# A change to a kernel

A Trainium2 kernel in raw Bass. Each change is traced through the code before it is run; then its result is given, and at the end why.

## The inputs

From the reference program:

~~~python
D_MODEL = 1024
BATCH = 1
SEQ = 512
DEPTH = 2
N_MIXERS = 2
CHUNK = 128
GMLP_WIDTH = D_MODEL
GMLP_GROUPS = 8
GMLP_GROUP_DIM = GMLP_WIDTH // GMLP_GROUPS
RWKV_HEAD = 64
RWKV_HEADS = D_MODEL // RWKV_HEAD
DECAY_LORA = 64
AAA_LORA = 64
MV_LORA = 32
GATE_LORA = 160
D_FF = 4 * D_MODEL
N_A = (DEPTH + 1) // 2
N_B = DEPTH // 2
N_VRES = max(N_B - 1, 0)
ALPHA = (2.0 * DEPTH) ** 0.25
BETA = (8.0 * DEPTH) ** -0.25
LN_EPS = 1e-5
GN_EPS = 64e-5
kernel_name = 'hybrid_gmlp_rwkv7_deepnorm_trunk'
~~~

The reference program's inputs, by name, type and shape:

~~~text
x: float32 [1, 512, 1024]
ln1_g: float32 [2, 1024]
ln1_b: float32 [2, 1024]
ln2_g: float32 [2, 1024]
ln2_b: float32 [2, 1024]
ffn_w1: float32 [2, 1024, 4096]
ffn_w2: float32 [2, 4096, 1024]
gm_w_in: float32 [1, 1024, 2048]
gm_vn_g: float32 [1, 1024]
gm_vn_b: float32 [1, 1024]
gm_ws: float32 [1, 8, 128, 128]
gm_bs: float32 [1, 8, 128]
gm_w_out: float32 [1, 1024, 1024]
rw_mu: float32 [1, 6, 1024]
rw_w_rkv: float32 [1, 3, 1024, 1024]
rw_w0: float32 [1, 1024]
rw_w1: float32 [1, 1024, 64]
rw_w2: float32 [1, 64, 1024]
rw_a0: float32 [1, 1024]
rw_a1: float32 [1, 1024, 64]
rw_a2: float32 [1, 64, 1024]
rw_g1: float32 [1, 1024, 160]
rw_g2: float32 [1, 160, 1024]
rw_k_k: float32 [1, 1024]
rw_k_a: float32 [1, 1024]
rw_r_k: float32 [1, 16, 64]
rw_gn_g: float32 [1, 1024]
rw_gn_b: float32 [1, 1024]
rw_w_o: float32 [1, 1024, 1024]
rw_v0: float32 [0, 1024]
rw_v1: float32 [0, 1024, 32]
rw_v2: float32 [0, 32, 1024]
~~~

## The kernel

This version passes the check below. Parts that the changes do not touch are left out, as marked.

~~~python
import math
from contextlib import ExitStack
import concourse.bass as bass
from concourse import mybir
P = 128
SLOTS = 4
LN_EPS = 1e-5
GN_EPS = 64e-5
BASE = 8
LEVELS = (8, 16, 32, 64)
ALU = mybir.AluOpType
ACT = mybir.ActivationFunctionType
# ... lines 13 to 30 left out
def trunk(nc, x, ln1_g, ln1_b, ln2_g, ln2_b, ffn_w1, ffn_w2, gm_w_in, gm_vn_g, gm_vn_b, gm_ws, gm_bs,
          gm_w_out, rw_mu, rw_w_rkv, rw_w0, rw_w1, rw_w2, rw_a0, rw_a1, rw_a2, rw_g1, rw_g2, rw_k_k,
          rw_k_a, rw_r_k, rw_gn_g, rw_gn_b, rw_w_o, out):
    _, S, D = x.shape
    depth, _, FF = ffn_w1.shape
    GROUPS = gm_ws.shape[1]
    TT, KT, FT = S // P, D // P, FF // P
    ALPHA = (2.0 * depth) ** 0.25
    HALF = D // 2
    HEADS, N = rw_r_k.shape[1:]
    LORA, GLORA = rw_w1.shape[2], rw_g1.shape[2]
# ... lines 42 to 45 left out
    assert (S, D, HALF) == (512, 1024, 512) and GROUPS == KT and HH * N == HALF
# ... lines 47 to 52 left out
    stream = [("v", "rows", KT, rows(gm_w_in[0], D)), ("u", "columns", KT, columns(gm_w_in[0][:, 0:D])),
              ("gm_out", "rows", KT, rows(gm_w_out[0])),
              ("up0", "columns", FT, columns(ffn_w1[0])), ("down0", "rows", FT, rows(ffn_w2[0])),
              ("key", "rows", KT, rows(rw_w_rkv[0, 1])), ("receptance", "rows", KT, rows(rw_w_rkv[0, 0])),
              ("value", "rows", KT, rows(rw_w_rkv[0, 2])), ("rw_out", "rows", KT, rows(rw_w_o[0])),
              ("up1", "columns", FT, columns(ffn_w1[1])), ("down1", "rows", FT, rows(ffn_w2[1]))]
# ... lines 59 to 61 left out
    first_slab, first_act, at, act_at = {}, {}, 0, 0
    for name, kind, count, _ in stream:
        first_slab[name] = at
        at += count
        if kind == "rows":
            first_act[name] = act_at
            act_at += count
    with ExitStack() as ctx:
# ... lines 70 to 85 left out
        a_hi = sb("a_hi", [P, SLOTS, S], F32R)
# ... lines 87 to 92 left out
        big = sb("big", [P, FT, S])
# ... lines 94 to 100 left out
        v_tok = sb("v_tok", [P, TT, D], at=place["big"])
        uT = sb("uT", [P, KT, S], at=place["big"] + 16384)
        gatedT = sb("gatedT", [P, KT, S], at=place["big"] + 32768)
        ws_in = sb("ws_in", [P, GROUPS, P], at=place["big"] + 49152)
        wsT = sb("wsT", [P, GROUPS, P], at=place["big"] + 53248)
        bs_all = sb("bs_all", [P, GROUPS, P], at=place["big"] + 57344)
# ... lines 107 to 114 left out
        cursor[:] = place["big"] + (FT * S - 4 * D) * 4, place["gains"]
        k_k, k_a, r_k = (over(name, [P, D]) for name in ("k_k", "k_a", "r_k"))
# ... lines 117 to 122 left out
        cursor[:] = place["xT_hi"], place["k_k"]
        lw1 = over("lw1", [P, KT, LORA])
        la1 = over("la1", [P, KT, LORA])
        lg1 = over("lg1", [P, KT, GLORA])
        lw2 = over("lw2", [LORA + 1, D])
        la2 = over("la2", [LORA + 1, D])
        lg2 = over("lg2", [P, D])
        lg2b = over("lg2b", [GLORA - P, D])
        assert cursor[0] <= place["big"]
        low_w = over("low_w", [LORA + 1, S])
        low_a = over("low_a", [LORA + 1, S])
        low_g = over("low_g", [P, S])
        low_gb = over("low_gb", [GLORA - P, S])
# ... lines 136 to 139 left out
        cursor[:] = place["xT_hi"], place["k_k"]
# ... lines 141 to 167 left out
        yT = sb("yT", [P, KT, S], at=place["big"])
        gn = sb("gn", [P, 2, D], at=place["gains"])
# ... lines 170 to 189 left out
        bank = [ctx.enter_context(nc.psum_tensor(f"bank{b}", [P, S], F32)) for b in range(8)]
        raw_in = [sem(f"raw_in{j}") for j in range(SLOTS)]
        w_hi_ready, w_lo_ready, slab_used = sem("w_hi_ready"), sem("w_lo_ready"), sem("slab_used")
        a_hi_ready, a_lo_ready = sem("a_hi_ready"), sem("a_lo_ready")
        tile_summed = sem("tile_summed")
        bank_read = sem("bank_read")
# ... lines 196 to 200 left out
        var_ready, std_ready, x_ready, v_ready = sem("var_ready"), sem("std_ready"), sem("x_ready"), sem("v_ready")
        mixed, gated = sem("mixed"), sem("gated")
        dve_done, pool_done = sem("dve_done"), sem("pool_done")
        stored = sem("stored")
        lora_in, rw_in, gn_in = sem("lora_in"), sem("rw_in"), sem("gn_in")
        lora_mixed, lora_used, lora_summed, low_ready = sem("lora_mixed"), sem("lora_used"), sem("lora_summed"), sem("low_ready")
# ... lines 207 to 230 left out
        def steps(engine, iteration):
            iteration(Step(0, 0), None, Step(0, 1))
            with engine.Fori(0, (STEPS - 2) // 2) as i:
# ... lines 234 to 238 left out
        def _(sp):
            sp.dma_start(x_tok[:], x[0].rearrange("(t p) n -> p t n", p=P)).then_inc(x_in, 16)
            def load(name, source, i, j):
                n0 = first_slab[name]
                if n0 + j >= SLOTS or not isinstance(i, int) or i > 0:
                    sp.wait_ge(w_lo_ready, i * SLOTS + (n0 + j - SLOTS + 1))
                dst = raw[:, j, :]
                if dict((s[0], s[1]) for s in stream)[name] == "columns":
                    dst = dst.rearrange("p (k c) -> p k c", c=P)
                sp.dma_start(dst, source(i * SLOTS + j)).then_inc(raw_in[j], 16)
            def load_early(t, half):
                sp.dma_start(early[:, half, :, :],
                             proj[0:4, t, :, half * HALF:(half + 1) * HALF].rearrange("u p n -> p u n")
                             ).then_inc(early_in[half], 16)
            def load_late(t, half):
                sp.dma_start(late[:, half, :, :],
                             proj[4:6, t, :, half * HALF:(half + 1) * HALF].rearrange("u p n -> p u n")
                             ).then_inc(late_in[half], 16)
            for name, _, count, source in stream:
                if count == KT:
                    for i in range(count // SLOTS):
                        for j in range(SLOTS):
                            if (name, i, j) == ("rw_out", 0, 1):
                                for z in range(2):
                                    sp.wait_ge(stage_out[z], 16 * 5 * TT // 2)
                                load_early(0, 0)
                                load_early(0, 1)
                                for z in range(2):
                                    sp.wait_ge(stage_out[z], 16 * 6 * TT // 2)
                                load_late(0, 0)
                                load_late(0, 1)
                                with sp.Fori(1, TT) as t:
                                    for half in range(2):
                                        sp.wait_ge(bonus_ready, t * 2 + (half - 1))
                                        load_early(t, half)
                                        sp.wait_ge(late_used, t * 2 + (half - 1))
# ... lines 275 to 282 stand in the diff
            sp.dma_start(out[0].rearrange("(t p) n -> p t n", p=P), x_tok[:]).then_inc(stored, 16)
            sp.wait_ge(stored, 16)
        @block.gpsimd
        def _(pool):
            nc.gpsimd.memset(ident[:], 0.0).then_inc(pool_done, 1)
            pool.wait_ge(pool_done, 1)
            nc.gpsimd.affine_select(out=ident[:], in_=ident[:], compare_op=ALU.not_equal, fill=1.0, base=0,
                                    pattern=[[-1, P]], channel_multiplier=1).then_inc(ident_ready, 1)
            pool.wait_ge(ws_arrived, 16)
            nc.gpsimd.affine_select(out=ws_in[:], in_=ws_in[:], compare_op=ALU.is_ge, fill=0.0, base=0,
                                    pattern=[[0, GROUPS], [-1, P]], channel_multiplier=1).then_inc(ws_masked, 1)
            def low_weights(i, j):
                pool.wait_ge(w_hi_ready, i * SLOTS + (j + 1))
                nc.gpsimd.tensor_tensor(w_lo[:, j, :], raw[:, j, :], w_hi[:, j, :].bitcast(F32),
                                        ALU.subtract).then_inc(w_lo_ready, 1)
            def low_groups(first, end):
                with pool.Fori(first, end) as i:
                    for j in range(SLOTS):
                        low_weights(i, j)
            low_groups(0, first_slab["key"] // SLOTS)
            pool.wait_ge(squared, FT + 2)
# ... lines 304 to 331 left out
            low_groups(first_slab["key"] // SLOTS, first_slab["rw_out"] // SLOTS)
            pool.wait_ge(gn_in, 32)
            pool.wait_ge(rw_in, 48)
# ... lines 335 to 346 left out
            def scale_k(n):
                now, gain = early[:, n.half], k_a[:, n.half * HALF:(n.half + 1) * HALF]
# ... lines 349 to 357 left out
            def bonus_terms(n):
# ... lines 359 to 364 left out
                nc.gpsimd.tensor_tensor(rk[:], rk[:], r_k[:, col], ALU.mult).then_inc(rk_ready, 1)
            def finish(s):
# ... lines 367 to 380 left out
                link(3, nc.gpsimd.tensor_tensor(yc[:], yc[:], gn[:, 0, col], ALU.mult))
                link(4, nc.gpsimd.tensor_tensor(yc[:], yc[:], gn[:, 1, col], ALU.add))
# ... lines 383 to 396 left out
            pool.wait_ge(a_lo_ready, first_act["value"] + KT)
            scale_k(Step(0, 0))
            pool.wait_ge(slab_used, first_slab["rw_out"])
# ... lines 400 to 402 left out
            low_groups(first_slab["rw_out"] // SLOTS, SLABS // SLOTS)
        @block.scalar
        def _(act):
            nc.scalar.dma_start(ws_in[:], gm_ws[0].rearrange("g t s -> t g s")).then_inc(ws_arrived, 16)
            nc.scalar.dma_start(mu_rows[:], rw_mu[0].rearrange("m (k p) -> (m k) p", p=P)).then_inc(mu_in, 16)
            nc.scalar.dma_start(bs_all[:], gm_bs.partition_broadcast(P).rearrange("p a g t -> p (a g) t")
                                ).then_inc(bs_arrived, 16)
            def load_gains(q, g, b):
                if q:
                    act.wait_ge(x_ready if q > 1 else v_ready, max(q - 1, 1) * TT)
                nc.scalar.dma_start(gains[:, 0, :], g.partition_broadcast(P).rearrange("p a n -> p (a n)")
                                    ).then_inc(gains_in, 16)
                nc.scalar.dma_start(gains[:, 1, :], b.partition_broadcast(P).rearrange("p a n -> p (a n)")
                                    ).then_inc(gains_in, 16)
            def round_weights(i, j, n0):
                n0, j = n0 + j // SLOTS * SLOTS, j % SLOTS
                act.wait_ge(raw_in[j], i * 16 + 16 * (n0 // SLOTS + 1))
                if not isinstance(i, int) or n0 + i * SLOTS >= SLOTS:
                    act.wait_ge(slab_used, i * SLOTS + (n0 + j - SLOTS + 1))
                nc.scalar.activation(w_hi[:, j, :], raw[:, j, :], ACT.Copy).then_inc(w_hi_ready, 1)
            AHEAD = 2
            def ahead(i, j, n0):
# ... lines 425 to 443 stand in the diff
                for j in range(AHEAD, SLOTS):
                    ahead(count // SLOTS - 1, j, first_slab[name])
            def turned(times, t, rounded=False):
                for h in range(2):
                    b = 2 * t + h
                    act.wait_ge(x_turned, times * 2 * TT + b + 1)
                    dst = (xT_hi[:, 4 * h:4 * h + 4, t * P:(t + 1) * P] if rounded
                           else xT[:, 4 * h:4 * h + 4, PAD + t * P:PAD + (t + 1) * P])
                    nc.scalar.activation(dst, bank[b][:].rearrange("p (k t) -> p k t", t=P), ACT.Copy
                                         ).then_inc(xT_ready, 1)
            def std_of(norm, t):
                act.wait_ge(var_ready, norm * TT + t + 1)
                nc.scalar.activation(std[:], mean_var[:, 1:2], ACT.Sqrt).then_inc(std_ready, 1)
            def finish_norm(name, count, norm, times, rounded=False):
                for t in range(TT):
                    if t == TT - 1:
                        next_weights(name, count)
# ... lines 461 to 464 left out
                if rounded:
                    for j in range(SLOTS - AHEAD, SLOTS):
                        round_weights(count // SLOTS, j, first_slab[name])
# ... lines 468 to 475 left out
            for h in range(2):
                act.wait_ge(wsT_summed, h + 1)
                nc.scalar.activation(wsT[:, 4 * h:4 * h + 4, :], bank[6 + h][:].rearrange("p (g t) -> p g t", t=P),
                                     ACT.Copy).then_inc(wsT_ready, 1)
            act.wait_ge(mu_turned, 1)
            nc.scalar.activation(mu[:].rearrange("p m k -> p (m k)"), bank[5][:, 0:6 * KT], ACT.Copy
                                 ).then_inc(mu_ready, 1)
            act.wait_ge(xT_ready, 2 * TT)
            row_product("v", KT, lambda k: xT[:, k, PAD:])
            for t in range(TT):
                if t < TT - 1:
                    act.wait_ge(tile_summed, t + 1)
                else:
                    next_weights("v", KT)
                    act.wait_ge(slab_used, first_slab["u"])
                for h in range(2):
                    nc.scalar.activation(v_tok[:, t, h * HALF:(h + 1) * HALF], bank[2 * t + h][:], ACT.Gelu
                                         ).then_inc(v_read, 1)
            for f in range(KT):
                n0 = first_slab["u"]
                ahead(f // SLOTS, f % SLOTS, n0)
                if f in (1, 2, 3, 4):
                    std_of(0, f - 1)
                act.wait_ge(slab_used, n0 + f + 1)
                nc.scalar.activation(uT[:, f, :], bank[f % SLOTS][:], ACT.Gelu).then_inc(bank_read, 1)
# ... lines 501 to 515 stand in the diff
                    if layer or not (isinstance(i, int) and i == 0 and j < 2):
                        act.wait_ge(squared, i * SLOTS + (FT * layer + j + 1))
                    nc.scalar.activation(relu[:, j % 2, :], bank[j][:], ACT.Relu).then_inc(bank_read, 1)
                    if further:
                        round_weights(i, j + SLOTS, n0)
                with act.Fori(0, FT // SLOTS - 1) as i:
                    for j in range(SLOTS):
# ... lines 523 to 547 stand in the diff
                    act.wait_ge(stage_out[z % 2], 16 * (z // 2))
                for h in range(2):
                    nc.scalar.activation(stage[:, z % 2, h * HALF:(h + 1) * HALF], bank[2 * t + h][:], function
                                         ).then_inc(proj_read, 1)
                act.wait_ge(proj_read, 2 * z + 2)
                nc.scalar.dma_start(proj[(SIG, AA, 4 + GG, KK, RR, 4 + VV)[u], t], stage[:, z % 2, :]).then_inc(stage_out[z % 2], 16)
            def square_kk(n):
                act.wait_ge(kk_scaled, n.nth(1, 1))
                nc.scalar.activation(scratch[:], kkn[:], ACT.Square).then_inc(kk_squared, 1)
            def norm_of(n):
                act.wait_ge(ss_ready, n.nth(1, 1))
                nc.scalar.activation(small[:, NORM, :], small[:, SQ, :], ACT.Sqrt).then_inc(norm_ready, 1)
            products = ("key", "receptance", "value")
            def left_operand(u, k):
                act.wait_ge(x_mixed, u * KT + k + 1)
                nc.scalar.activation(a_hi[:, k % SLOTS, :], mix[:, k % SLOTS, :], ACT.Copy).then_inc(a_hi_ready, 1)
            for u, function in enumerate((ACT.Sigmoid, ACT.Sigmoid, ACT.Copy)):
                for t in range(TT):
# ... lines 566 to 569 left out
            for u, name in enumerate(products):
                n0 = first_slab[name]
# ... lines 572 to 579 left out
                for t in range(TT):
                    if t < TT - 1:
                        act.wait_ge(tile_summed, row_products.index(name) * (TT - 1) + t + 1)
                    else:
# ... lines 584 to 586 left out
                        act.wait_ge(slab_used, n0 + KT)
                    projected(3 + u, t, ACT.Copy)
# ... lines 589 to 595 left out
            def copy_x(s):
                act.wait_ge(x_summed, s.nth(1, 1))
                nc.scalar.activation(xs[:], bank[4][:], ACT.Copy).then_inc(xs_ready, 1)
            def copy_u(s):
                act.wait_ge(u_summed, s.nth(1, 1))
                nc.scalar.activation(us[:], bank[5][:], ACT.Copy).then_inc(us_ready, 1)
# ... lines 602 to 607 left out
            def iteration(q, s, n):
                for p in range(PAIRS):
                    act.wait_ge(turned_summed, q.nth(PAIRS, p + 1))
                    nc.scalar.activation(turned4[:, q.half, p].rearrange("p a t -> p (a t)"), bank[4 + p][:],
                                         ACT.Copy).then_inc(turned_ready, 1)
                for z in range(STAGES):
                    if z in ON_ACT:
                        for g in range(2):
                            act.wait_ge(inv_summed, q.nth(2 * STAGES, 2 * z + g + 1))
                            nc.scalar.activation(inverse[q.half][z][3][:, 4 * g:4 * g + 4, :],
                                                 bank[2 * (z % 2) + g][:].rearrange("p (h t) -> p h t", t=P), ACT.Copy
# ... lines 619 to 633 left out
            for z in range(2):
                act.wait_ge(stage_out[z], 16 * 6 * TT // 2)
            steps(act, iteration)
            last_step = Step(0, STEPS - 1)
            copy_x(last_step)
            copy_u(last_step)
            square_y(last_step)
            std_y(last_step)
            act.wait_ge(late_used, STEPS)
            next_weights("value", KT)
            load_gains(3, ln1_g[1:2], ln1_b[1:2])
            for t in range(TT):
                for h in range(2):
                    act.wait_ge(y_turned, 2 * t + h + 1)
                    nc.scalar.activation(yT[:, 4 * h:4 * h + 4, t * P:(t + 1) * P],
                                         bank[2 * t + h][:].rearrange("p (k t) -> p k t", t=P), ACT.Copy
                                         ).then_inc(yT_ready, 1)
            act.wait_ge(yT_ready, 2 * TT)
# ... lines 652 to 658 stand in the diff
            done = Tally(dve_done)
            def then(instruction):
                dve.wait_ge(dve_done, done.inc(instruction))
            then(nc.vector.memset(xT[:, :, 0:PAD], 0.0))
            then(nc.vector.memset(relu[:], 0.0))
            nc.vector.memset(stats[:, 0, :], 0.0).then_inc(squared, 1)
            nc.vector.memset(stats[:, 1, :], 0.0).then_inc(squared, 1)
            def low_of(i, j, m0, source):
                dve.wait_ge(a_hi_ready, i * SLOTS + (m0 + j + 1))
                nc.vector.tensor_tensor(a_lo[:, j, :], source(i * SLOTS + j), a_hi[:, j, :].bitcast(F32),
                                        ALU.subtract).then_inc(a_lo_ready, 1)
            def groups(count, body):
                if count == KT:
                    for i in range(count // SLOTS):
                        for j in range(SLOTS):
                            body(i, j)
                else:
                    with dve.Fori(0, count // SLOTS) as i:
                        for j in range(SLOTS):
                            body(i, j)
# ... lines 679 to 691 left out
            def residual_norm(name, which, times, split=True):
                dve.wait_ge(gains_in, 32 * (which + 2))
                product = [s[0] for s in stream if s[1] == "rows"].index(name)
                for t in range(TT):
                    if t < TT - 1:
                        dve.wait_ge(tile_summed, product * (TT - 1) + t + 1)
                    else:
                        dve.wait_ge(slab_used, first_slab[name] + dict((s[0], s[2]) for s in stream)[name])
# ... lines 700 to 704 left out
                    normalise(x_tok[:, t, :], (which + 1) * TT + t, x_ready)
# ... lines 706 to 715 left out
                    nc.vector.tensor_tensor(xT_lo[:, k, t * P:(t + 1) * P],
                                            bank[2 * t + h][:].rearrange("p (k t) -> p k t", t=P),
                                            xT_hi[:, k, t * P:(t + 1) * P].bitcast(F32), ALU.subtract
                                            ).then_inc(xT_split, 1)
            def split_x(t, times):
                dve.wait_ge(xT_ready, times * 2 * TT + 2 * (t + 1))
                here = slice(t * P, (t + 1) * P)
                src = xT[:, :, PAD + t * P:PAD + (t + 1) * P]
                then(nc.vector.tensor_copy(xT_hi[:, :, here], src))
                for h in range(2):
                    k = slice(4 * h, 4 * h + 4)
                    nc.vector.tensor_tensor(xT_lo[:, k, here], src[:, k, :], xT_hi[:, k, here].bitcast(F32),
                                            ALU.subtract).then_inc(xT_split, 1)
            for t in range(TT):
                split_x(t, 0)
            groups(KT, lambda i, j: low_of(i, j, first_act["v"], lambda k: xT[:, k, PAD:]))
            dve.wait_ge(gains_in, 32)
            for t in range(TT):
# ... lines 734 to 739 stand in the diff
                dve.wait_ge(bank_read, g + 1)
                nc.vector.tensor_tensor(chunk, bank[4 + g % 4][:].rearrange("p (c t) -> p c t", t=P),
                                        bs_all[:, g:g + 1, :].broadcast_to([P, TT, P]), ALU.add
                                        ).then_inc(gated, 1)
# ... lines 744 to 758 stand in the diff
            nc.vector.memset(low_a[LORA:LORA + 1, :], 1.0).then_inc(ones_ready, 1)
            dve.wait_ge(mu_ready, 1)
            dve.wait_ge(xT_ready, 3 * 2 * TT)
            R_MIX, W_MIX, K_MIX, V_MIX, A_MIX, G_MIX = range(6)
            def mix_into(dst, k, m):
                return nc.vector.scalar_tensor_tensor(dst, xxT[:, k, :], mu[:, m, k:k + 1], xT[:, k, PAD:],
                                                      ALU.mult, ALU.add)
            for k in range(KT):
                then(nc.vector.tensor_tensor(xxT[:, k, :], xT[:, k, PAD - 1:PAD - 1 + S], xT[:, k, PAD:],
                                             ALU.subtract))
                if k >= 2:
                    dve.wait_ge(lora_used, k - 1)
                for m, which in enumerate((W_MIX, A_MIX, G_MIX)):
                    mix_into(lora_mix[:, k % 2, m, :], k, which).then_inc(lora_mixed, 1)
            for u, (name, which) in enumerate((("key", K_MIX), ("receptance", R_MIX), ("value", V_MIX))):
                m0 = first_act[name]
                def mix_slab(k):
                    if u * KT + k >= SLOTS:
# ... lines 777 to 780 left out
                for k in range(KT):
                    low_of(k // SLOTS, k % SLOTS, m0, lambda k: mix[:, k % SLOTS, :])
                    if k + 2 < KT:
                        mix_slab(k + 2)
            dve.wait_ge(rw_in, 48)
# ... lines 786 to 796 left out
            def scale_kk(n):
                dve.wait_ge(early_in[n.half], n.loaded())
                nc.vector.tensor_tensor(kkn[:], early[:, n.half, KK, :], k_k[:, n.half * HALF:(n.half + 1) * HALF],
# ... lines 800 to 941 left out
            dve.wait_ge(slab_used, first_slab["rw_out"])
# ... lines 943 to 957 left out
            variance_y(last_step)
            rstd_y(last_step)
            groups(KT, lambda i, j: low_of(i, j, first_act["rw_out"], lambda k: yT[:, k, :]))
            residual_norm("rw_out", 2, 3)
            mlp(1, KT + FT)
            residual_norm("down1", 3, None)
        @block.tensor
        def _(pe):
            def slab_arrived(n):
                pe.wait_ge(w_hi_ready, n + 1)
                pe.wait_ge(w_lo_ready, n + 1)
            def row_tile(j, t, start, stop):
                tok = slice(t * P, (t + 1) * P)
                for a, ws in ((a_hi, (w_hi, w_lo)), (a_lo, (w_hi,))):
                    for w in ws:
                        for h in range(2):
                            last = nc.tensor.matmul(bank[2 * t + h][:], a[:, j, tok], w[:, j, h * HALF:(h + 1) * HALF],
# ... lines 975 to 981 stand in the diff
                    pe.wait_ge(w_lo_ready, i * SLOTS + (n0 + j + 1))
                    pe.wait_ge(a_hi_ready, i * SLOTS + (m0 + j + 1))
                    pe.wait_ge(a_lo_ready, i * SLOTS + (m0 + j + 1))
# ... lines 985 to 991 stand in the diff
                        last.then_inc(slab_used, 1)
                group(0, True)
                if count > 2 * SLOTS:
                    with pe.Fori(1, count // SLOTS - 1) as i:
                        group(i, False)
                for t in range(TT):
                    for j in range(SLOTS):
                        if t == 0:
                            arrived(count // SLOTS - 1, j)
                        last = row_tile(j, t, False, j == SLOTS - 1)
                        if t == TT - 1:
                            last.then_inc(slab_used, 1)
                            if turning is not None and j == 1:
                                turn_x(turning, 1)
                    if t < TT - 1:
                        last.then_inc(tile_summed, 1)
                    if turning is not None and t == 2:
                        turn_x(turning, 0)
                if turning is not None and not split_turns:
                    for t in range(2, TT):
                        turn_x(turning, t)
            def column_slab(i, j, n0, tokens=slice(0, S), used=True):
                pe.wait_ge(w_hi_ready, i * SLOTS + (n0 + j + 1))
                pe.wait_ge(w_lo_ready, i * SLOTS + (n0 + j + 1))
                for k in range(KT):
                    col = slice(k * P, (k + 1) * P)
                    dst = bank[j][:, tokens]
                    nc.tensor.matmul(dst, w_hi[:, j, col], xT_hi[:, k, tokens], start=k == 0, stop=False)
                    nc.tensor.matmul(dst, w_hi[:, j, col], xT_lo[:, k, tokens], start=False, stop=False)
                    last = nc.tensor.matmul(dst, w_lo[:, j, col], xT_hi[:, k, tokens], start=False,
                                            stop=k == KT - 1)
                if used:
                    last.then_inc(slab_used, 1)
            def turn_x(norms, t):
                if norms is not None:
                    pe.wait_ge(x_ready, norms * TT + t + 1)
                for h in range(2):
                    for k in range(4):
                        last = nc.tensor.transpose(bank[2 * t + h][:, k * P:(k + 1) * P],
                                                   x_tok[:, t, (4 * h + k) * P:(4 * h + k + 1) * P], ident[:])
                    last.then_inc(x_turned, 1)
            pe.wait_ge(x_in, 16)
            pe.wait_ge(ident_ready, 1)
            for t in range(TT):
                turn_x(None, t)
            pe.wait_ge(ws_masked, 1)
            for h in range(2):
                pe.wait_ge(xT_ready, 7 + h)
                for g in range(4):
                    last = nc.tensor.transpose(bank[6 + h][:, g * P:(g + 1) * P], ws_in[:, 4 * h + g, :], ident[:])
                last.then_inc(wsT_summed, 1)
            pe.wait_ge(xT_ready, 2 * TT)
            pe.wait_ge(mu_in, 16)
            nc.tensor.transpose(bank[5][:, 0:6 * KT], mu_rows[:], ident[0:6 * KT, 0:6 * KT]).then_inc(mu_turned, 1)
            pe.wait_ge(wsT_ready, 2)
# ... lines 1047 to 1069 stand in the diff
                for f in range(SLOTS):
                    column_slab(0, f, n0, slice(0, 2 * P), False)
                    if f >= 2:
                        turn_x(norms, f)
                pe.wait_ge(xT_split, splits + 2 * TT)
                for f in range(SLOTS):
                    column_slab(0, f, n0, slice(2 * P, S))
                with pe.Fori(1, FT // SLOTS) as i:
# ... lines 1078 to 1091 stand in the diff
                                                start=k == 0, stop=k == KT - 1)
                if k < KT - 1:
                    last.then_inc(lora_used, 1)
# ... lines 1095 to 1103 stand in the diff
                        for n, (a, w) in enumerate(terms):
                            last = nc.tensor.matmul(bank[2 * t + h][:], a[:, t * P:(t + 1) * P],
                                                    w[:, h * HALF:(h + 1) * HALF], start=n == 0,
                                                    stop=n == len(terms) - 1)
                    last.then_inc(bank_projected, 1)
            for u, name in enumerate(("key", "receptance", "value")):
                row_product(name, KT, None, lambda t: pe.wait_ge(proj_read, 8 * (u + 2) + 2 * t + 2))
            pe.wait_ge(masks_ready, 1)
            def head(ap, h):
                return ap[:, h * N:(h + 1) * N]
            def log_decays(n):
                sig = early[:, n.half, SIG, :]
                pe.wait_ge(early_in[n.half], n.loaded())
                nc.tensor.matmul(bank[4][:], cumulate[:], sig, start=True, stop=True)
                for p in range(PAIRS):
                    last = nc.tensor.matmul(bank[5][:, 2 * p:2 * p + 2], sig[:, p * P:(p + 1) * P],
                                            halves[:], start=True, stop=True)
                last.then_inc(cum_summed, 1)
            def interactions(q):
                pe.wait_ge(exp_ready, q.nth(4, 4))
                pe.wait_ge(tok_ready, q.nth(4, 4))
                for p in range(PAIRS):
                    c = slice(p * P, (p + 1) * P)
                    for a, source in enumerate((tok_ar[:, A_, c], tok_ar[:, R_, c],
                                                tok_bk[:, q.half, 0, c], tok_bk[:, q.half, 1, c])):
                        last = nc.tensor.transpose(bank[4 + p][:, a * P:(a + 1) * P], source, ident[:])
                    last.then_inc(turned_summed, 1)
                for p in range(PAIRS):
                    pe.wait_ge(turned_ready, q.nth(PAIRS, p + 1))
                    for e in range(2):
# ... lines 1134 to 1138 left out
                        for g, left in enumerate((B_, K_)):
# ... lines 1140 to 1187 left out
            def iteration(q, s, n):
                interactions(q)
                for z, (what, left, right, _, _, next_to_last) in enumerate(inverse[q.half]):
                    for g in range(2):
# ... lines 1192 to 1203 left out
                        for h in range(4 * g, 4 * g + 4):
                            dst = bank[2 * (z % 2) + g][:, (h % 4) * P:(h % 4 + 1) * P]
                            if what == "turn":
                                last = nc.tensor.transpose(dst, left[:, h, :], ident[:])
                            else:
                                last = nc.tensor.matmul(dst, left[:, h, :], right[:, h, :], start=True, stop=True)
                        last.then_inc(inv_summed, 1)
                    if z > 0:
                        continue
# ... lines 1213 to 1241 left out
            row_product("rw_out", KT, 2, split_turns=True)
            mlp(1, 2, 4 * TT, KT + FT, None)
_INS = ["x", "ln1_g", "ln1_b", "ln2_g", "ln2_b", "ffn_w1", "ffn_w2", "gm_w_in", "gm_vn_g", "gm_vn_b", "gm_ws",
        "gm_bs", "gm_w_out", "rw_mu", "rw_w_rkv", "rw_w0", "rw_w1", "rw_w2", "rw_a0", "rw_a1", "rw_a2", "rw_g1",
        "rw_g2", "rw_k_k", "rw_k_a", "rw_r_k", "rw_gn_g", "rw_gn_b", "rw_w_o"]
# ... lines 1247 to 1260 left out
~~~

## The check

Each version is built for the chip and then run in the instruction-level simulator with its race detector on. The run must end, and the outputs must be finite and agree with the reference within bounds. A version can fail by a data race, a semaphore race, a deadlock, NaN or inf, wrong values, a read of memory that it has not written, or a refusal by the build. The simulator fills memory that was never written with NaN and refuses most reads of bytes that still belong to an earlier tile.

## Change 1, to the kernel above

~~~diff
--- before.py
+++ after.py
@@ -275,8 +275,29 @@
                                         load_late(t, half)
                                 sp.wait_ge(late_used, STEPS)
                             load(name, source, i, j)
+                        if (name, i) == ("key", 0):
+                            sp.wait_ge(slab_used, first_slab["key"])
+                            for row, vector in ((k_k, rw_k_k), (k_a, rw_k_a),
+                                                (r_k, rw_r_k.rearrange("a h n -> a (h n)"))):
+                                sp.dma_start(row[:], vector.partition_broadcast(P).rearrange("p a n -> p (a n)")
+                                             ).then_inc(rw_in, 16)
+                            sp.wait_ge(x_ready, 2 * TT)
+                            for g, vector in enumerate((rw_gn_g, rw_gn_b)):
+                                sp.dma_start(gn[:, g, :], vector.partition_broadcast(P).rearrange("p a n -> p (a n)")
+                                             ).then_inc(gn_in, 16)
                 else:
-                    with sp.Fori(0, count // SLOTS) as i:
+                    for j in range(SLOTS):
+                        load(name, source, 0, j)
+                    if name == "down0":
+                        sp.wait_ge(slab_used, first_slab["down0"])
+                        for dst, small_source in ((lw1[:], rw_w1[0].rearrange("(k p) n -> p k n", p=P)),
+                                                  (la1[:], rw_a1[0].rearrange("(k p) n -> p k n", p=P)),
+                                                  (lg1[:], rw_g1[0].rearrange("(k p) n -> p k n", p=P)),
+                                                  (lw2[0:LORA, :], rw_w2[0]), (lw2[LORA:LORA + 1, :], rw_w0),
+                                                  (la2[0:LORA, :], rw_a2[0]), (la2[LORA:LORA + 1, :], rw_a0),
+                                                  (lg2[:], rw_g2[0, 0:P]), (lg2b[:], rw_g2[0, P:GLORA])):
+                            sp.dma_start(dst, small_source).then_inc(lora_in, 16)
+                    with sp.Fori(1, count // SLOTS) as i:
                         for j in range(SLOTS):
                             load(name, source, i, j)
             sp.wait_ge(x_ready, 4 * TT)
@@ -425,19 +446,22 @@
                 if isinstance(i, int) and n0 + i * SLOTS + j + AHEAD >= SLABS:
                     return
                 round_weights(i, j + AHEAD, n0)
-            def row_product(name, count, source, wait_source=None):
+            def row_product(name, count, source, wait_source=None, begun=0):
                 n0 = first_slab[name]
                 def group(i, aheads):
                     for j in range(SLOTS):
                         if j < aheads:
                             ahead(i, j, n0)
+                        if isinstance(i, int) and i * SLOTS + j < begun:
+                            continue
                         if wait_source is not None:
                             wait_source(i * SLOTS + j)
                         nc.scalar.activation(a_hi[:, j, :], source(i * SLOTS + j), ACT.Copy).then_inc(a_hi_ready, 1)
                 if count == KT:
                     group(0, SLOTS)
                 else:
-                    with act.Fori(0, count // SLOTS - 1) as i:
+                    group(0, SLOTS)
+                    with act.Fori(1, count // SLOTS - 1) as i:
                         group(i, SLOTS)
                 group(count // SLOTS - 1, AHEAD)
             def next_weights(name, count):
@@ -501,15 +525,7 @@
             load_gains(1, ln1_g[0:1], ln1_b[0:1])
             row_product("gm_out", KT, lambda k: gatedT[:, k, :], lambda k: act.wait_ge(gated, 2 * k + 2))
             finish_norm("gm_out", KT, 1, 1, True)
-            def load_small():
-                for dst, source in ((lw1[:], rw_w1[0].rearrange("(k p) n -> p k n", p=P)),
-                                    (la1[:], rw_a1[0].rearrange("(k p) n -> p k n", p=P)),
-                                    (lg1[:], rw_g1[0].rearrange("(k p) n -> p k n", p=P)),
-                                    (lw2[0:LORA, :], rw_w2[0]), (lw2[LORA:LORA + 1, :], rw_w0),
-                                    (la2[0:LORA, :], rw_a2[0]), (la2[LORA:LORA + 1, :], rw_a0),
-                                    (lg2[:], rw_g2[0, 0:P]), (lg2b[:], rw_g2[0, P:GLORA])):
-                    nc.scalar.dma_start(dst, source).then_inc(lora_in, 16)
-            def mlp(layer, up_before, loads_between=False):
+            def mlp(layer):
                 n0 = first_slab[f"up{layer}"]
                 def up_body(i, j, further=True):
                     act.wait_ge(slab_used, i * SLOTS + (n0 + j + 1))
@@ -523,25 +539,18 @@
                         up_body(i, j)
                 for j in range(SLOTS):
                     up_body(FT // SLOTS - 1, j, j < AHEAD)
+                    if j < 2:
+                        nc.scalar.activation(a_hi[:, j, :], big[:, j, :], ACT.Copy).then_inc(a_hi_ready, 1)
                 act.wait_ge(squared, FT * (layer + 1) + 2)
-                if loads_between:
-                    load_small()
-                row_product(f"down{layer}", FT, lambda k: big[:, k, :])
+                row_product(f"down{layer}", FT, lambda k: big[:, k, :], begun=2)
             load_gains(2, ln2_g[0:1], ln2_b[0:1])
-            mlp(0, KT, loads_between=True)
+            mlp(0)
             finish_norm("down0", FT, 2, 2)
-            for row, source in ((k_k, rw_k_k), (k_a, rw_k_a), (r_k, rw_r_k.rearrange("a h n -> a (h n)"))):
-                nc.scalar.dma_start(row[:], source.partition_broadcast(P).rearrange("p a n -> p (a n)")
-                                    ).then_inc(rw_in, 16)
-            act.wait_ge(x_ready, 2 * TT)
-            for g, source in enumerate((rw_gn_g, rw_gn_b)):
-                nc.scalar.dma_start(gn[:, g, :], source.partition_broadcast(P).rearrange("p a n -> p (a n)")
-                                    ).then_inc(gn_in, 16)
             act.wait_ge(lora_summed, 1)
-            nc.scalar.activation(low_w[0:LORA, :], bank[0][0:LORA, :], ACT.Tanh).then_inc(low_ready, 1)
-            nc.scalar.activation(low_a[0:LORA, :], bank[1][0:LORA, :], ACT.Copy).then_inc(low_ready, 1)
-            nc.scalar.activation(low_g[:], bank[2][:], ACT.Sigmoid).then_inc(low_ready, 1)
-            nc.scalar.activation(low_gb[:], bank[3][0:GLORA - P, :], ACT.Sigmoid).then_inc(low_ready, 1)
+            nc.scalar.activation(low_w[0:LORA, :], bank[4][0:LORA, :], ACT.Tanh).then_inc(low_ready, 1)
+            nc.scalar.activation(low_a[0:LORA, :], bank[5][0:LORA, :], ACT.Copy).then_inc(low_ready, 1)
+            nc.scalar.activation(low_g[:], bank[6][:], ACT.Sigmoid).then_inc(low_ready, 1)
+            nc.scalar.activation(low_gb[:], bank[7][0:GLORA - P, :], ACT.Sigmoid).then_inc(low_ready, 1)
             def projected(u, t, function, weights=None):
                 z = u * TT + t
                 if z >= 2:
@@ -652,7 +661,7 @@
             row_product("rw_out", KT, lambda k: yT[:, k, :])
             finish_norm("rw_out", KT, 3, 3, True)
             load_gains(4, ln2_g[1:2], ln2_b[1:2])
-            mlp(1, KT + FT)
+            mlp(1)
             finish_norm("down1", FT, 4, None)
         @block.vector
         def _(dve):
@@ -734,6 +743,8 @@
                 dve.wait_ge(v_read, 2 * t + 2)
                 normalise(v_tok[:, t, :], t, v_ready)
             dve.wait_ge(bs_arrived, 16)
+            def low_gated(k):
+                low_of(k // SLOTS, k % SLOTS, first_act["gm_out"], lambda k: gatedT[:, k, :])
             for g in range(GROUPS):
                 dve.wait_ge(mixed, g + 1)
                 chunk = gatedT[:, g, :].rearrange("p (c t) -> p c t", t=P)
@@ -744,15 +755,31 @@
                 dve.wait_ge(gated, 2 * g + 1)
                 nc.vector.tensor_tensor(gatedT[:, g, :], gatedT[:, g, :], uT[:, g, :], ALU.mult
                                         ).then_inc(gated, 1)
-            groups(KT, lambda i, j: low_of(i, j, first_act["gm_out"], lambda k: gatedT[:, k, :]))
+                if 2 <= g < 2 + SLOTS - 1:
+                    low_gated(g - 2)
+            for k in range(SLOTS - 1, KT):
+                low_gated(k)
             residual_norm("gm_out", 0, 1)
             def mlp(layer, up_before):
                 def square(i, j):
                     dve.wait_ge(bank_read, i * SLOTS + (up_before + j + 1))
                     nc.vector.tensor_tensor(big[:, i * SLOTS + j, :], relu[:, j % 2, :], relu[:, j % 2, :],
                                             ALU.mult).then_inc(squared, 1)
-                groups(FT, square)
-                groups(FT, lambda i, j: low_of(i, j, first_act[f"down{layer}"], lambda k: big[:, k, :]))
+                def low(i, j):
+                    low_of(i, j, first_act[f"down{layer}"], lambda k: big[:, k, :])
+                last = FT // SLOTS - 1
+                with dve.Fori(0, last) as i:
+                    for j in range(SLOTS):
+                        square(i, j)
+                for j in range(SLOTS):
+                    square(last, j)
+                    if j < 2:
+                        low(0, j)
+                for j in range(2, SLOTS):
+                    low(0, j)
+                with dve.Fori(1, last + 1) as i:
+                    for j in range(SLOTS):
+                        low(i, j)
             mlp(0, KT)
             residual_norm("down0", 1, 2, False)
             then(nc.vector.memset(low_w[LORA:LORA + 1, :], 1.0))
@@ -975,7 +1002,8 @@
                                                     start=start and a is a_hi and w is w_hi,
                                                     stop=stop and a is a_lo)
                 return last
-            def row_product(name, count, turning=None, bank_free=None, split_turns=False):
+            def row_product(name, count, turning=None, bank_free=None, split_turns=False,
+                            first_tiles=range(TT)):
                 n0, m0 = first_slab[name], first_act[name]
                 def arrived(i, j):
                     pe.wait_ge(w_hi_ready, i * SLOTS + (n0 + j + 1))
@@ -985,7 +1013,7 @@
                 def group(i, start):
                     for j in range(SLOTS):
                         arrived(i, j)
-                        for t in range(TT):
+                        for t in first_tiles if start and j == 0 else range(TT):
                             if start and j == 0 and bank_free is not None:
                                 bank_free(t)
                             last = row_tile(j, t, start and j == 0, False)
@@ -1047,23 +1075,25 @@
             pe.wait_ge(mu_ready, 1)
             row_product("v", KT)
             pe.wait_ge(xT_split, 2 * TT)
+            def mix_tokens(g):
+                pe.wait_ge(v_ready, TT)
+                if g >= 4:
+                    pe.wait_ge(gated, 2 * (g - 4) + 1)
+                for c in range(TT):
+                    last = nc.tensor.matmul(bank[4 + g % 4][:, c * P:(c + 1) * P], v_tok[:, c, g * P:(g + 1) * P],
+                                            wsT[:, g, :], start=True, stop=True)
+                last.then_inc(mixed, 1)
             for f in range(KT):
                 if f < 4:
                     pe.wait_ge(v_read, f + 1)
                 else:
                     pe.wait_ge(bank_read, f - 3)
                 column_slab(f // SLOTS, f % SLOTS, first_slab["u"])
-            pe.wait_ge(v_ready, TT)
-            for g in range(GROUPS):
-                if g >= 4:
-                    pe.wait_ge(gated, 2 * (g - 4) + 1)
-                for c in range(TT):
-                    last = nc.tensor.matmul(bank[4 + g % 4][:, c * P:(c + 1) * P], v_tok[:, c, g * P:(g + 1) * P],
-                                            wsT[:, g, :], start=True, stop=True)
-                last.then_inc(mixed, 1)
-            pe.wait_ge(bank_read, KT)
-            pe.wait_ge(gated, 2 * GROUPS)
-            row_product("gm_out", KT, 0, split_turns=True)
+                if f >= KT // 2:
+                    for g in (2 * f - KT, 2 * f - KT + 1):
+                        mix_tokens(g)
+            row_product("gm_out", KT, 0, split_turns=True, bank_free=lambda t: (
+                pe.wait_ge(bank_read, KT - 2 + 2 * t) if t < 2 else pe.wait_ge(gated, 2 * (KT - 6 + 2 * t - 1) + 1)))
             def mlp(layer, norms, splits, up_before, turning):
                 n0 = first_slab[f"up{layer}"]
                 pe.wait_ge(xT_split, splits + TT)
@@ -1078,14 +1108,14 @@
                     for j in range(SLOTS):
                         pe.wait_ge(bank_read, i * SLOTS + (up_before + j - SLOTS + 1))
                         column_slab(i, j, n0)
-                pe.wait_ge(bank_read, up_before + FT)
-                row_product(f"down{layer}", FT, turning)
+                row_product(f"down{layer}", FT, turning, first_tiles=(2, 3, 0, 1),
+                            bank_free=lambda t: pe.wait_ge(bank_read, up_before + FT - (2 - 2 * t if t < 2 else 4)))
             mlp(0, 0, 2 * TT, KT, 1)
             pe.wait_ge(xT_ready, 3 * 2 * TT)
             pe.wait_ge(lora_in, 16 * 9)
             for k in range(KT):
-                for m, products in enumerate((((0, lw1[:, k, :]),), ((1, la1[:, k, :]),),
-                                              ((2, lg1[:, k, 0:P]), (3, lg1[:, k, P:GLORA])))):
+                for m, products in enumerate((((4, lw1[:, k, :]),), ((5, la1[:, k, :]),),
+                                              ((6, lg1[:, k, 0:P]), (7, lg1[:, k, P:GLORA])))):
                     pe.wait_ge(lora_mixed, 3 * k + m + 1)
                     for b, w in products:
                         last = nc.tensor.matmul(bank[b][0:w.shape[1], :], w, lora_mix[:, k % 2, m, :],
@@ -1095,9 +1125,11 @@
                 else:
                     last.then_inc(lora_summed, 1)
             pe.wait_ge(ones_ready, 1)
-            pe.wait_ge(low_ready, 4)
+            pe.wait_ge(low_ready, 1)
             for u, terms in enumerate((((low_w, lw2),), ((low_a, la2),), ((low_g, lg2), (low_gb, lg2b)))):
                 for t in range(TT):
+                    if (u, t) == (0, 2):
+                        pe.wait_ge(low_ready, 4)
                     for h in range(2):
                         if u:
                             pe.wait_ge(proj_read, 8 * (u - 1) + 2 * t + h + 1)
~~~

### Trace

**Step 1. The hunks in order.**
- SP stream: the `rw_in` and `gn_in` row loads move to SP after key group 0, behind `slab_used` and `x_ready`. The nine `lora_in` loads move to SP within `down0`. The column and FT loops peel trip 0.
- ACT `row_product`: new `begun`; trip 0 of the FT loop is peeled.
- ACT `mlp`: `load_small` goes; two `a_hi` roundings move among the last `up_body` calls.
- ACT LoRA: the small DMAs go; banks 0-3 become 4-7 for `low_w`, `low_a`, `low_g`, `low_gb`.
- DVE gMLP: `low_gated` is called inside the g loop for g = 2, 3, 4, and the rest after it.
- DVE `mlp`: `low(0, 0)` and `low(0, 1)` move among the last squares.
- PE `row_product`: new `first_tiles` order.
- PE gMLP: `mix_tokens` interleaves with the u slabs for f >= 4; `gm_out` takes `bank_free` in place of two full waits.
- PE `mlp`: `bank_free` and tile order (2, 3, 0, 1) for the down product.
- PE LoRA: banks 4-7, and a `low_ready` wait split in two.

**Step 2. SP loads.** Does the overlay of `lw1` and its fellows on `xT_hi` meet live readers? SP does `sp.wait_ge(slab_used, first_slab["down0"])`, which PE reaches only after every up0 slab has been multiplied. Those slabs are the consumers of `xT_hi` and `xT_lo` there. `assert cursor[0] <= place["big"]` keeps the overlay below `big`. The count still fits: nine loads of 16 against `pe.wait_ge(lora_in, 16 * 9)`.

The rows `k_k`, `k_a`, `r_k` lie at the end of `big`. The wait `slab_used >= first_slab["key"]` means every down0 slab was multiplied, hence every `a_hi` and `a_lo` was made from `big`. `gn` lies on `gains`, and `x_ready >= 2 * TT` is kept. The earlier waits for `rw_in` (48) and `gn_in` (32) still match.

**Step 3. Peeled loops.** The FT loops run trip 0, then Fori(1, 8) on SP; on ACT trip 0, Fori(1, 7), then the last group. All 8 groups are covered once. For `begun=2`, ACT skips `a_hi` for k = 0 and 1 but still calls `ahead`, so each of the 32 `a_hi_ready` increments occurs once.

**Step 4. mixing early: banks and v.** Could `mix_tokens` overwrite banks 4-7 while v is being read? It waits `v_ready >= 4`; each `normalise(v_tok...)` follows `v_read >= 2t + 2`, so all eight Gelu reads are over. Does that wait block ACT? At f = 4, ACT runs `std_of(0, 3)` before `act.wait_ge(slab_used, n0 + f + 1)`, and PE issues slab 4 before mixing. v_ready can reach 4.

Trips: f = 4 mixes g = 0, 1; f = 5 mixes 2, 3; f = 6 mixes 4, 5 with waits gated >= 1 and 3; f = 7 mixes 6, 7 with waits 5 and 7.

**Step 5. `bank_free` numbers for gm_out.** t = 0: bank_read >= 6, so f = 4 and 5 have left banks 0 and 1. t = 1: bank_read >= 8. t = 2: gated >= 2*(8-6+4-1)+1 = 11, the add of g = 5, bank 5. t = 3: gated >= 15, the add of g = 7, bank 7. The bank reads are therefore ordered before the overwrites. What these waits demand, though, is that DVE reach g = 7 before slab 0 of gm_out can finish.

**Step 6. DVE's order against that demand.** First slabs: v 0, u 8, gm_out 16. First acts: v 0, gm_out 8. In the loop DVE makes gated 2g+1 and 2g+2, then for `2 <= g < 2 + SLOTS - 1`, that is g = 2, 3, 4, runs `low_gated(g - 2)`. `low_of` does `dve.wait_ge(a_hi_ready, ...)` with values 9, 10, 11.

- g = 0, 1: gated reaches 4. PE's mixes of 4 and 5 pass, slab f = 7 runs, and ACT leaves the u loop.
- g = 2: gated 6, then a_hi_ready >= 9.
- g = 3: gated 8, then a_hi_ready >= 10.
- g = 4: gated 10, then a_hi_ready >= 11.

Can ACT supply 9, 10 and 11 while DVE stands there?

**Step 7. ACT's side.** Its gm_out group calls `ahead(i, j, n0)` before each `a_hi`.
- j = 0: `round_weights(0, 2, 16)` waits slab_used >= 16+2-4+1 = 15. That is u slab 6, done. The source wait gated >= 2 holds. a_hi_ready = 9.
- j = 1: `round_weights(0, 3, 16)` waits slab_used >= 16, which is u slab 7, done. gated >= 4 holds. a_hi_ready = 10.
- j = 2: `round_weights(0, 4, 16)` folds to n0 = 20, j = 0, and waits slab_used >= 20-4+1 = 17. This is gm_out slab 0, because w_hi slot 0 still holds it. The rounding of k = 2, which would give 11, comes after it on ACT's queue. The Trainium skill's ScalarE and PSUM pages describe ACT's queue as strict FIFO, so the rounding cannot pass.

**Step 8. PE's side.** Slab 0 of gm_out raises slab_used to 17 only at `last.then_inc(slab_used, 1)`, after the loop over t. Tile 0 needs a_hi 9, a_lo 9 and bank_read 6: met. Tile 1 needs bank_read 8: met. Tile 2 needs gated >= 11. DVE has made 10 and is held at `low_gated(2)`.

Could gated 11 come from elsewhere? Only DVE's g loop increments `gated`, and g = 5 comes after `low_gated(2)` on that queue. So DVE waits for a_hi_ready 11 from ACT, ACT for slab_used 17 from PE, and PE for gated 11 from DVE. That closes a cycle of three. It does not depend on timing: each engine's order is fixed and no other increment feeds the three semaphores here. In the old text the g loop had no wait on `a_hi_ready`, so the cycle is new.

**Step 9. The mlp hunks.** Does the same shape recur? DVE runs `low(0, 0)` and `low(0, 1)` among squares 28 and 29. ACT rounds k = 0 and 1 right after `up_body(7, 0)` and `up_body(7, 1)`, with no `ahead` in front. The two remaining `low(0, 2..3)` follow every square, and PE's bank_free asks only for ACT's `bank_read`. No cycle there. For tiles 2 and 3 the wait is up_before+28, for tile 0 up_before+30, for tile 1 up_before+32; banks 0-3 hold the last four up slabs, so tile 0's banks 0, 1 and tile 1's 2, 3 are covered.

**Step 10. LoRA banks.** Banks 4-7 held the turned x of tiles 2 and 3; `pe.wait_ge(xT_ready, 3 * 2 * TT)` puts ACT's reads first. Projections for u = 0, t = 0, 1 write banks 0-3 after `low_ready >= 1`, and t = 2 waits for all four. Low_w is the first operand, and it is ready at 1.

**Step 11. Weighing.** The cycle of steps 6 to 8 falls in the first layer's gm_out product, before the LoRA and mlp changes are reached, and it is met on every schedule. The other hunks close. The forecast is that the run stops with DVE at g = 4, ACT at the rounding of gm_out slab 4, and PE at tile 2.

Verdict before the run: it deadlocks (chance of passing: 3 in 100).

### Result

The version deadlocked.

~~~text
DeadlockException: Deadlock detected!
simulate(): machine quiescent with 33 timeline(s) still parked — deadlock:
  core 0 I-1107: parked on SemWait { wait: SyncWait { sync_type: semaphore, id: 106, ant_name: Some("slab_used"), wait_mode: sem_ge_imm, wait_value: Some(17), wait_reg: None }, receive_overhead_ns: 8 }
  core 0 I-183: parked on SemWait { wait: SyncWait { sync_type: semaphore, id: 105, ant_name: Some("w_lo_ready"), wait_mode: sem_ge_imm, wait_value: Some(21), wait_reg: None }, receive_overhead_ns: 0 }
  core 0 I-2376: parked on SemWait { wait: SyncWait { sync_type: semaphore, id: 107, ant_name: Some("a_hi_ready"), wait_mode: sem_ge_imm, wait_value: Some(11), wait_reg: None }, receive_overhead_ns: 7 }
  core 0 I-4400: parked on SemWait { wait: SyncWait { sync_type: semaphore, id: 129, ant_name: Some("gated"), wait_mode: sem_ge_imm, wait_value: Some(11), wait_reg: None }, receive_overhead_ns: 29 }
[cut]
~~~

## Trying a fix

Steps 6 to 8 found it. In the message, which is cut, I-1107 waits for slab_used 17 (ACT), I-2376 for a_hi_ready 11 (DVE) and I-4400 for gated 11 (PE). The repair has to move low_gated(2) behind gated 11; only g = 4 sets off the cycle.

~~~diff
--- before.py
+++ after.py
@@ -756,7 +756,7 @@
                 nc.vector.tensor_tensor(gatedT[:, g, :], gatedT[:, g, :], uT[:, g, :], ALU.mult
                                         ).then_inc(gated, 1)
-                if 2 <= g < 2 + SLOTS - 1:
+                if 2 <= g < SLOTS:
                     low_gated(g - 2)
-            for k in range(SLOTS - 1, KT):
+            for k in range(SLOTS - 2, KT):
                 low_gated(k)
             residual_norm("gm_out", 0, 1)
~~~

The loop now calls low_gated(0) and low_gated(1), whose counts 9 and 10 need only slab_used 15 and 16 from the u slabs. DVE then reaches gated 11 and 15, PE finishes slab 0, and ACT can give 11. The range from 2 keeps eight low halves in order, so a_lo_ready is unchanged. The mlp, LoRA and moved loads run for the first time; their printed counts close, but left-out overlays keep some risk. Chance of passing: 88 in 100.

The patched version passed the check.

The run confirms that the cycle is gone and the whole change passes in the simulator; the patched version was not run on a chip. The patch cures the fault and gives up only the overlap of `low_gated(2)` with the g loop. "behind gated 11" falls short: tile 3 waits for 15. "has to" is too strong: ACT could round k = 2 before its `ahead`. No hunk was tested alone.

## Why change 1 failed

The rule comes from code and message: each queue keeps its order, so a wait moved into a loop may need nothing that depends on that loop's later increments. For `low_gated(2)` the bound is 15, from tile 3's `bank_free`. Before the change the g loop preceded the `low_of` calls, and PE waited `gated` 2 * GROUPS before gm_out. A chip would hang too (not run): the debugging page names unsatisfiable semaphore waits as a cause.

The trace in hindsight. Steps 6 to 8 decided it, and the run bears them out. Step 7's attribution to "ScalarE and PSUM pages" is better given to the PSUM and TensorE pages; the conclusion stands. Step 5 already held the full bound, that DVE must reach g = 7 before slab 0 of gm_out can finish. The patched version leaves the other hunks as they were, so the closings of steps 2, 3, 4, 9 and 10 are borne out in the simulator only. No second fault showed. The `gated`, `a_hi_ready` and `slab_used` lines of the cycle are all printed.

To carry over. When a consumer's step is moved into the loop that feeds it, or a full wait is cut into per-tile waits, write each engine's queue order with its semaphore values and see whether the moved wait needs an increment that its own queue makes later.
